# A change to a kernel

A Trainium2 kernel in Tile. Each change is traced through the code before it is run; then its result is given, and at the end why.

## The inputs

From the reference program:

~~~python
D_MODEL = 1024
BATCH = 1
SEQ = 1024
DEPTH = 2
CONV_WIDTH_MIX = D_MODEL // 2
CONV_GROUPS = 8
CONV_K = 3
DIFF_HEADS = 4
DIFF_HEAD_DIM = 64
DIFF_WIDTH = DIFF_HEADS * 2 * DIFF_HEAD_DIM
IN_WIDTH = 3 * CONV_WIDTH_MIX + 3 * DIFF_WIDTH
SPLITS = [CONV_WIDTH_MIX, 2 * CONV_WIDTH_MIX, 3 * CONV_WIDTH_MIX,
          3 * CONV_WIDTH_MIX + DIFF_WIDTH, 3 * CONV_WIDTH_MIX + 2 * DIFF_WIDTH]
Q_BLOCK = 128
ROPE_THETA = 10000.0
SUBLN_EPS = 1e-5
RWKV_HEAD = 64
RWKV_HEADS = D_MODEL // RWKV_HEAD
LORA_DECAY = 64
LORA_AAA = 64
LORA_MV = 32
LORA_GATE = 160
GN_EPS = 64e-5
D_FF = 2816
FFN_CONV_K = 3
DN_ALPHA = (2 * DEPTH) ** 0.25
DN_BETA = (8 * DEPTH) ** -0.25
LN_EPS = 1e-5
N_EVEN = (DEPTH + 1) // 2
N_ODD = DEPTH // 2
kernel_name = 'hybrid_shortconv_diffattn_rwkv7_deepnorm'
~~~

The reference program's inputs, by name, type and shape:

~~~text
x: float32 [1, 1024, 1024]
ev_w_in: float32 [1, 1024, 3072]
ev_conv_w: float32 [1, 3, 512]
ev_lam_q1: float32 [1, 64]
ev_lam_k1: float32 [1, 64]
ev_lam_q2: float32 [1, 64]
ev_lam_k2: float32 [1, 64]
ev_subln_g: float32 [1, 128]
ev_w_out: float32 [1, 1024, 1024]
rw_mix: float32 [1, 6, 1024]
rw_w_r: float32 [1, 1024, 1024]
rw_w_k: float32 [1, 1024, 1024]
rw_w_v: float32 [1, 1024, 1024]
rw_w_o: float32 [1, 1024, 1024]
rw_w0: float32 [1, 1024]
rw_w1: float32 [1, 1024, 64]
rw_w2: float32 [1, 64, 1024]
rw_a0: float32 [1, 1024]
rw_a1: float32 [1, 1024, 64]
rw_a2: float32 [1, 64, 1024]
rw_g1: float32 [1, 1024, 160]
rw_g2: float32 [1, 160, 1024]
rw_k_k: float32 [1, 1024]
rw_k_a: float32 [1, 1024]
rw_r_k: float32 [1, 16, 64]
rw_gn_g: float32 [1, 1024]
rw_gn_b: float32 [1, 1024]
rw_v0: float32 [0, 1024]
rw_v1: float32 [0, 1024, 32]
rw_v2: float32 [0, 32, 1024]
ffn_w_up: float32 [2, 1024, 5632]
ffn_conv_w: float32 [2, 3, 5632]
ffn_conv_b: float32 [2, 5632]
ffn_w_down: float32 [2, 2816, 1024]
ln1_g: float32 [2, 1024]
ln1_b: float32 [2, 1024]
ln2_g: float32 [2, 1024]
ln2_b: float32 [2, 1024]
~~~

## The kernel

This version passes the check below. Parts that the changes do not touch are left out, as marked.

~~~python
import math
from contextlib import ExitStack
import numpy as np
import concourse.bass as bass
import concourse.tile as tile
from concourse import mybir
from concourse._compat import with_exitstack
F32 = mybir.dt.float32
F32R = mybir.dt.float32r
AF = mybir.ActivationFunctionType
ALU = mybir.AluOpType
AX = mybir.AxisListType
P = 128
T = 1024
D = 1024
KT = D // P
FF = 2816
NC = FF // P
ALPHA = 4.0 ** 0.25
LN_EPS = 1e-5
GN_EPS = 64e-5
SUB_EPS = 1e-5
LAM_INIT = 0.8 - 0.6 * math.exp(-0.0)
DECAY_C = math.exp(-0.5)
NEG = -1.0e30
AHEAD = 1500
# ... lines 27 to 36 left out
NPAR = _n
class Kern:
    def __init__(self, ctx, tc, ins, out):
        self.ctx, self.tc, self.nc = ctx, tc, tc.nc
        self.ins, self.out = ins, out
        nc = self.nc
        self.uid = 0
        self.pu = ctx.enter_context(tc.tile_pool(name="pu", bufs=40))
        self.pw = ctx.enter_context(tc.tile_pool(name="pw", bufs=6))
        self.pr = ctx.enter_context(tc.tile_pool(name="pr", bufs=2))
        self.ph = ctx.enter_context(tc.tile_pool(name="ph", bufs=2))
        self.ps = ctx.enter_context(tc.tile_pool(name="ps", bufs=4))
        self.pc = ctx.enter_context(tc.tile_pool(name="pc", bufs=1))
        self.pA = ctx.enter_context(tc.tile_pool(name="pA", bufs=2, space=bass.MemoryType.PSUM))
        self.pB = ctx.enter_context(tc.tile_pool(name="pB", bufs=4, space=bass.MemoryType.PSUM))
        self.pd = ctx.enter_context(tc.tile_pool(name="pd", bufs=1, space=bass.MemoryType.DRAM))
        self.par = self.pc.tile([P, NPAR], F32, name="par")
        nc.sync.dma_start(self.par, ins["par"])
        self.ident = self.pc.tile([P, P], F32, name="ident")
        nc.sync.dma_start(self.ident, ins["ident"])
        self.mhalf = self.pc.tile([P, 16], F32, name="mhalf")
        nc.vector.memset(self.mhalf, -0.5)
    def nm(self, s):
        self.uid += 1
        return f"{s}_{self.uid}"
    def U(self, s="u", dt=F32, shape=(P, 1024)):
        return self.pu.tile(list(shape), dt, tag="u", name=self.nm(s))
    def W(self, s="w", dt=F32R):
        return self.pw.tile([P, 1024], dt, tag="w", name=self.nm(s))
    def RAW(self, s="raw"):
        return self.pr.tile([P, 1024], F32, tag="raw", name=self.nm(s))
    def H(self, s="h"):
        return self.ph.tile([P, 512], F32, tag="h", name=self.nm(s))
    def S(self, w, s="s", tag=None, bufs=None):
        kw = {"bufs": bufs} if bufs else {}
        return self.ps.tile([P, w], F32, tag=tag or f"s{w}", name=self.nm(s), **kw)
    def A(self, s="psA"):
        return self.pA.tile([P, 1024], F32, tag="A", name=self.nm(s))
    def B(self, s="psB"):
        return self.pB.tile([P, 512], F32, tag="B", name=self.nm(s))
    def pc_(self, name, i=0):
        o, w = _cols[name]
        return self.par[:, o + i:o + i + 1]
    def split(self, raw, hi, lo):
        self.nc.scalar.copy(hi, raw)
        self.nc.vector.tensor_sub(lo, raw, hi.bitcast(F32))
    def load_split(self, src, alloc, s="w"):
        raw = self.RAW()
        self.nc.sync.dma_start(raw, src)
        hi, lo = alloc(s + "h", F32R), alloc(s + "l", F32R)
        self.split(raw, hi, lo)
        return hi, lo
    def mm3(self, ps, ah, al, bh, bl, first, last):
        nc = self.nc
        nc.tensor.matmul(ps, ah, bh, start=first, stop=False)
        nc.tensor.matmul(ps, ah, bl, start=False, stop=False)
        nc.tensor.matmul(ps, al, bh, start=False, stop=last)
    def split_half(self, src, s="x"):
        t = self.U(s, F32R)
        self.nc.scalar.copy(t[:, :512], src)
        self.nc.vector.tensor_sub(t[:, 512:], src, t[:, :512].bitcast(F32))
        return t
    def col_tile(self, ps, wh, wl, xs, h):
        for kt in range(KT):
            ks = slice(kt * P, kt * P + P)
            x = xs[h][kt]
            self.mm3(ps, wh[:, ks], wl[:, ks], x[:, :512], x[:, 512:], kt == 0, kt == KT - 1)
    def ln_stats(self, r):
        nc = self.nc
        st = self.S(12, "bst")
        for j in range(2):
            nc.vector.bn_stats(st[:, j * 6:j * 6 + 6], r[:, j * 512:j * 512 + 512])
        mv = self.S(2, "mv")
        nc.vector.bn_aggr(mv, st)
        rs = self.S(1, "rstd")
        nc.gpsimd.tensor_scalar(rs, mv[:, 1:2], 1.0, LN_EPS, ALU.mult, ALU.add)
        nc.gpsimd.tensor_tensor(rs, rs, self.mhalf[:, 0:1], op=ALU.pow)
        return mv, rs
    def ln_norm(self, r):
        mv, rs = self.ln_stats(r)
        self.nc.vector.tensor_scalar(r, r, mv[:, 0:1], rs, ALU.subtract, ALU.mult)
        return r
    def bc_row(self, src_row, scale=None):
        t = self.U("bc")
        self.nc.sync.dma_start(t, src_row.broadcast_to([P, D]))
        if scale is not None:
            self.nc.gpsimd.tensor_scalar(t, t, scale, 0.0, ALU.mult, ALU.add)
        return t
    def ln_affine(self, dst, z, gbc, bbc, eng):
        eng.tensor_tensor(dst, z, gbc, op=ALU.mult)
        eng.tensor_tensor(dst, dst, bbc, op=ALU.add)
    def to_channels(self, zs, half, gname, bname, xs=None, xf=None):
        nc = self.nc
        hs = slice(half * 512, half * 512 + 512)
        for kt in range(KT):
# ... lines 132 to 223 left out
    def mixer0(self):
        nc, ins = self.nc, self.ins
        xs = [[], []]
        for kt in range(KT):
# ... lines 228 to 233 left out
        mneg = self.pc.tile([P, P], F32, tag="sq", name="mneg")
        ones = self.pc.tile([P, 1], F32, name="ones")
# ... lines 236 to 239 left out
        subg = self.pc.tile([P, 1], F32, name="subg")
# ... lines 241 to 244 left out
        lam = self.pc.tile([P, 4], F32, name="lam")
# ... lines 246 to 254 left out
        vt = {}
        ya, yb = [None] * 4, [None] * 4
        def proj_half(w, h):
            ps = self.B("pj")
            self.col_tile(ps, w[0], w[1], xs, h)
            return ps
# ... lines 261 to 319 left out
        def softmax_tile(hd, i, ats, sub):
            L = (i + 1) * P
# ... lines 322 to 325 left out
            for m in range(2):
# ... lines 327 to 329 left out
                for c0 in range(0, L, 512):
                    cs = slice(c0, min(c0 + 512, L))
                    self.mm3(ps[:, cs], qh[ms, qs], ql[ms, qs], kh[ms, cs], kl[ms, cs], True, True)
                nc.vector.tensor_add(ps[:, i * P:L], ps[:, i * P:L], mneg)
                mx = self.S(1, "mx")
                nc.vector.tensor_reduce(mx, ps[:, :L], axis=AX.X, op=ALU.max, negate=True)
                p = self.U("p")
                nc.scalar.activation(p[:, :L], ps[:, :L], AF.Exp, bias=mx, accum_out=zz[:, m:m + 1])
# ... lines 338 to 340 left out
            nc.vector.tensor_mul(rz[:, 1:2], rz[:, 1:2], lam[:, 3:4])
            nc.vector.tensor_scalar(pm[1][:, :L], pm[1][:, :L], rz[:, 1:2], None, ALU.mult)
            nc.vector.scalar_tensor_tensor(pm[0][:, :L], pm[0][:, :L], rz[:, 0:1], pm[1][:, :L], ALU.mult, ALU.subtract)
            for g in range((i + 4) // 4):
                n = min(4, i + 1 - g * 4)
                ps = self.B("at")
                for j in range(n):
                    nc.tensor.transpose(ps[:, j * P:j * P + P], pm[0][:, (g * 4 + j) * P:(g * 4 + j + 1) * P], self.ident)
                psv = ps.rearrange("p (j q) -> p j q", q=P)[:, :n, :]
                hv = ats[0][g].rearrange("p (j q) -> p j q", q=256)[:, :n, sub * P:sub * P + P]
                lv = ats[1][g].rearrange("p (j q) -> p j q", q=256)[:, :n, sub * P:sub * P + P]
                nc.scalar.copy(hv, psv)
                nc.vector.tensor_sub(lv, psv, hv.bitcast(F32))
        def attention(hd, pump):
            ot = self.U("ot")
            yb[hd] = ot
            for qp in range(4):
                ng = (2 * qp + 1) // 4 + 1
                ats = ([self.U("ath", F32R) for _ in range(ng)], [self.U("atl", F32R) for _ in range(ng)])
                for sub in range(2):
                    softmax_tile(hd, 2 * qp + sub, ats, sub)
                    pump()
                vh, vl = vt[hd]
                ps = self.B("oT")
                nj = 2 * qp + 2
                for j in range(nj):
# ... lines 367 to 369 left out
                    self.mm3(ps[:, o:256], vh[:, js], vl[:, js], ats[0][g][:, b + o:b + 256], ats[1][g][:, b + o:b + 256], j == 0, j == nj - 1)
                nc.scalar.copy(ot[:, qp * 256:qp * 256 + 256], ps[:, :256])
            sq = self.U("sq")
            nc.scalar.activation(sq, ot, AF.Square)
            ps = self.B("ss")
            for t in range(8):
                nc.tensor.matmul(ps[:, t:t + 1], sq[:, t * P:t * P + P], ones, start=True, stop=True)
            rs = self.S(8, "rs")
            nc.vector.tensor_scalar(rs, ps[:, :8], 1.0 / P, SUB_EPS, ALU.mult, ALU.add)
            nc.gpsimd.tensor_tensor(rs, rs, self.mhalf[:, :8], op=ALU.pow)
            for h in range(2):
                ps = self.B("rb")
                for j in range(4):
                    t = h * 4 + j
                    nc.tensor.transpose(ps[:, j * P:j * P + P], rs[:, t:t + 1].broadcast_to([P, P]), self.ident)
                hs = slice(h * 512, h * 512 + 512)
                nc.vector.scalar_tensor_tensor(ot[:, hs], ot[:, hs], subg, ps, ALU.mult, ALU.mult)
        def seq(*gens):
            for g in gens:
                yield from g
        def run_all(g):
            for _ in g:
                pass
        run_all(seq(qk_unit(0, 0), qk_unit(0, 1), v_unit(0)))
        for hd in range(4):
            if hd < 3:
                fill = seq(qk_unit(hd + 1, 0), qk_unit(hd + 1, 1), v_unit(hd + 1), conv_unit(hd))
            else:
                fill = seq(conv_unit(3))
            attention(hd, lambda: (next(fill, None), next(fill, None)))
            run_all(fill)
        return self.token_operand(ya + yb)
    def token_operand(self, fs):
        ys = [[self.split_half(f[:, h * 512:h * 512 + 512], "y") for f in fs] for h in range(2)]
        def get(kt, t):
            y, o = ys[t // 4][kt], (t % 4) * P
            return y[:, o:o + P], y[:, 512 + o:512 + o + P]
        return get
    def rwkv(self, xf):
        nc, ins = self.nc, self.ins
        pc, pd = self.pc, self.pd
        par = self.par
        mixo = _cols["mix"][0]
        der = pc.tile([P, 80], F32, name="der")
        nc.vector.tensor_scalar(der[:, 0:48], par[:, mixo:mixo + 48], -1.0, 1.0, ALU.mult, ALU.add)
        for i, n in enumerate(("w0", "a0", "ka")):
            o = _cols[n][0]
            nc.vector.tensor_scalar(der[:, 48 + 8 * i:56 + 8 * i], par[:, o:o + 8], 0.5, 0.0, ALU.mult, ALU.add)
        nc.vector.tensor_scalar(der[:, 72:80], der[:, 64:72], -1.0, 1.0, ALU.mult, ALU.add)
        onem = lambda i: der[:, i:i + 1]
        hw0, ha0, hka, omk = (lambda c: der[:, 48 + c:49 + c]), (lambda c: der[:, 56 + c:57 + c]), (lambda c: der[:, 64 + c:65 + c]), (lambda c: der[:, 72 + c:73 + c])
        ind = pc.tile([P, 2], F32, name="ind")
        nc.sync.dma_start(ind, ins["ind"])
        blk = pc.tile([P, P], F32, tag="sq", name="blk")
        nc.sync.dma_start(blk, ins["blk"])
        msk = pc.tile([P, P], F32, name="msk")
        nc.sync.dma_start(msk, ins["msk"])
        gc = pc.tile([P, 2, 2, 2, 16], F32, name="gc")
        gateS = [pd.tile([4, P, T], F32, name=f"gateS{i}") for i in range(2)]
        rTS = [pd.tile([P, T], F32, name=f"rTS{i}") for i in range(8)]
        vTS = [pd.tile([P, T], F32, name=f"vTS{i}") for i in range(8)]
        bvS = [pd.tile([4, P, T], F32, name=f"bvS{i}") for i in range(2)]
        vS = pd.tile([8, P, D], F32, name="vS")
        kS = [[pd.tile([4, P, 2, 512], F32, name=f"kS{q}_{i}") for i in range(2)] for q in range(4)]
        def variant(i, kt):
            xm = self.U("xm")
            nc.scalar.activation(xm, xf[kt], AF.Identity, scale=onem(i * 8 + kt))
            nc.vector.scalar_tensor_tensor(xm[:, 1:], xf[kt][:, :T - 1], self.pc_("mix", i * 8 + kt), xm[:, 1:], ALU.mult, ALU.add)
            return xm
        def lora1(i, js):
            pss = []
            lws = []
            for j in js:
                lw = self.W("lw", F32)
                nc.sync.dma_start(lw, ins["lo1"][j])
                lws.append(lw)
                pss.append(self.A("lo"))
            for kt in range(KT):
                xm = variant(i, kt)
                for lw, ps in zip(lws, pss):
                    for h in range(2):
                        hs = slice(h * 512, h * 512 + 512)
                        nc.tensor.matmul(ps[:, hs], lw[:, kt * P:kt * P + P], xm[:, hs], start=kt == 0, stop=kt == KT - 1)
            return pss
        ga, gb = lora1(5, (2, 3))
        gf = self.U("gf")
        nc.scalar.activation(gf, ga, AF.Tanh, scale=0.5)
        nc.vector.tensor_scalar(gf, gf, 0.5, 0.5, ALU.mult, ALU.add)
        gah, gal = self.U("gah", F32R), self.U("gal", F32R)
        self.split(gf, gah, gal)
        gf2 = self.U("gf2")
        nc.scalar.activation(gf2, gb, AF.Tanh, scale=0.5)
        nc.vector.tensor_scalar(gf2, gf2, 0.5, 0.5, ALU.mult, ALU.add)
        gst, tmp = self.U("gst", F32R), self.U("gtmp", F32R)
        nc.scalar.copy(tmp, gf2)
        nc.scalar.copy(gst, gf2)
        nc.vector.tensor_sub(gst[32:64, :], gf2[32:64, :], tmp[32:64, :].bitcast(F32))
        w2a = self.load_split(ins["lo2"][2], self.W, "g2")
        raw = self.RAW()
        nc.sync.dma_start(raw, ins["lo2"][3])
        w2b, tmp = self.W("g2b"), self.W("g2t")
        nc.scalar.copy(tmp, raw)
        nc.scalar.copy(w2b[0:64, :], raw[0:64, :])
        nc.vector.tensor_sub(w2b[64:96, :], raw[64:96, :], tmp[64:96, :].bitcast(F32))
        for ct in range(8):
            cs = slice(ct * P, ct * P + P)
            ps = self.A("gt")
            for h in range(2):
                hs = slice(h * 512, h * 512 + 512)
                nc.tensor.matmul(ps[:, hs], w2a[0][:, cs], gah[:, hs], start=True, stop=False)
                nc.tensor.matmul(ps[:, hs], w2a[0][:, cs], gal[:, hs], start=False, stop=False)
                nc.tensor.matmul(ps[:, hs], w2a[1][:, cs], gah[:, hs], start=False, stop=False)
                nc.tensor.matmul(ps[:, hs], w2b[0:96, cs], gst[0:96, hs], start=False, stop=True)
            g = self.U("gate")
            nc.scalar.copy(g, ps)
            nc.sync.dma_start(gateS[ct // 4][ct % 4], g)
        def project(i, w, evac):
            xs = [[], []]
            for kt in range(KT):
                xm = variant(i, kt)
                for h in range(2):
                    xs[h].append(self.split_half(xm[:, h * 512:h * 512 + 512], "xv"))
            for ct in range(8):
                wh, wl = self.load_split(w[ct], self.W, "wp")
                ps = self.A("pr")
                for h in range(2):
                    self.col_tile(ps[:, h * 512:h * 512 + 512], wh, wl, xs, h)
                evac(ct, ps)
        def v_evac(ct, ps):
            f = self.U("vT")
            nc.scalar.copy(f, ps)
            nc.sync.dma_start(vTS[ct], f)
            o = self.U("vtok")
            for h in range(2):
                pt = self.B("vt")
                for j in range(4):
                    nc.tensor.transpose(pt[:, j * P:j * P + P], f[:, (h * 4 + j) * P:(h * 4 + j + 1) * P], self.ident)
                nc.scalar.copy(o[:, h * 512:h * 512 + 512], pt)
            nc.sync.dma_start(vS[:, :, ct * P:ct * P + P].rearrange("t p c -> p t c"), o.rearrange("p (t c) -> p t c", c=P))
        project(3, ins["wv"], v_evac)
        def r_evac(ct, ps):
            f = self.U("rT")
            nc.scalar.copy(f, ps)
            nc.sync.dma_start(rTS[ct], f)
        project(0, ins["wr"], r_evac)
        hid = self.U("hidlo", F32R)
        (wps,) = lora1(1, (0,))
        th = self.U("th")
        nc.scalar.activation(th, wps, AF.Tanh)
        whi = self.U("whi", F32R)
        nc.scalar.copy(whi, th)
        nc.vector.tensor_sub(hid[0:64, :], th[0:64, :], whi[0:64, :].bitcast(F32))
        (aps,) = lora1(4, (1,))
        ahi = self.U("ahi", F32R)
        nc.scalar.copy(ahi, aps)
        nc.vector.tensor_sub(hid[64:128, :], aps[64:128, :], ahi[64:128, :].bitcast(F32))
        def lora2_w(j, lo_first):
            raw = self.RAW()
            nc.sync.dma_start(raw, ins["lo2"][j])
            st, tmp = self.U("l2s", F32R), self.U("l2t", F32R)
            hi, lo = (slice(64, 128), slice(0, 64)) if lo_first else (slice(0, 64), slice(64, 128))
            nc.scalar.copy(tmp, raw)
            nc.scalar.copy(st[hi, :], raw[hi, :])
            nc.vector.tensor_sub(st[lo, :], raw[lo, :], tmp[lo, :].bitcast(F32))
            return st
        w2s = lora2_w(0, False)
        a2s = lora2_w(1, True)
        cmask = self.U("cmask")
        nc.sync.dma_start(cmask, ins["cmask"].broadcast_to([P, T]))
# ... lines 539 to 543 left out
        def lora2(st, rows, hi, cs):
            pss = []
            for h in range(2):
                hs = slice(h * 512, h * 512 + 512)
                ps = self.B("l2")
                nc.tensor.matmul(ps, st[:, cs], hi[:, hs], start=True, stop=False)
                nc.tensor.matmul(ps, st[rows, cs], hid[rows, hs], start=False, stop=True)
                pss.append(ps)
            return pss
        def k_evac(ct, psk):
            cs = slice(ct * P, ct * P + P)
            kk, sq, kp = self.U("kk"), self.U("sq"), self.U("kp")
            nc.scalar.activation(kk, psk, AF.Identity, scale=self.pc_("kk", ct))
            nc.scalar.activation(sq, kk, AF.Square)
            psa = lora2(a2s, slice(64, 128), ahi, cs)
            ta = self.U("ta")
            for h in range(2):
                nc.scalar.activation(ta[:, h * 512:h * 512 + 512], psa[h], AF.Tanh, scale=0.5, bias=ha0(ct))
            nc.scalar.activation(kp, ta, AF.Identity, scale=hka(ct), bias=omk(ct))
            nc.vector.tensor_mul(kp, kp, psk)
            psw = lora2(w2s, slice(0, 64), whi, cs)
            e1 = self.U("e1")
            e2 = self.U("e2")
            for h in range(2):
                nc.scalar.activation(e1[:, h * 512:h * 512 + 512], psw[h], AF.Tanh, scale=0.5, bias=hw0(ct))
            nc.gpsimd.tensor_scalar(e1, e1, 0.5, 0.5, ALU.mult, ALU.add)
            nc.vector.tensor_tensor_scan(e2, cmask, e1, 0.0, ALU.mult, ALU.add)
            nc.scalar.activation(e1, e2, AF.Exp, scale=-DECAY_C)
            nc.scalar.activation(e2, e2, AF.Exp, scale=DECAY_C)
            for hd in range(2):
                nc.scalar.copy(gc[half(ct % 4 // 2), ct // 4, ct % 2, hd, :], ch(e1)[hd * 64:hd * 64 + 64, :, 63])
            pss = self.B("ss")
            for t in range(8):
                nc.tensor.matmul(pss[:, 2 * t:2 * t + 2], sq[:, t * P:t * P + P], ind, start=True, stop=True)
            rs = self.S(16, "krs")
            nc.vector.tensor_scalar(rs, pss[:, :16], 1e-24, None, ALU.max)
            nc.gpsimd.tensor_tensor(rs, rs, self.mhalf, op=ALU.pow)
            yield
            rx = self.U("rx")
            nc.gpsimd.tensor_scalar(rx.rearrange("p (h o) -> p h o", o=64), rs.rearrange("p (h o) -> p h o", o=1).broadcast_to([P, 16, 64]), 1.0, 0.0, ALU.mult, ALU.add)
            for h in range(2):
                pt = self.B("kb")
                for j in range(4):
                    t = h * 4 + j
                    nc.tensor.transpose(pt[:, j * P:j * P + P], rx[:, t * P:t * P + P], self.ident)
                hs = slice(h * 512, h * 512 + 512)
                nc.vector.tensor_mul(kk[:, hs], kk[:, hs], pt)
            rT = self.U("rT")
            nc.sync.dma_start(rT, rTS[ct])
            ar = [self.U("ar") for _ in range(2)]
            for h in range(2):
                hs = slice(h * 512, h * 512 + 512)
                av, kv, ev = qac(ar[h]), qc(kk[:, hs]), qc(e1[:, hs])
                for q in range(2):
                    nc.vector.scalar_tensor_tensor(av[:, q, 0, :, 1:], kv[:, q, :, 1:], -1.0, ev[:, q, :, :63], ALU.mult, ALU.mult)
                nc.vector.tensor_scalar(av[:, :, 0, :, 0], kv[:, :, :, 0], -1.0, None, ALU.mult)
                nc.vector.tensor_mul(ar[h].rearrange("p (q a s) -> p q a s", q=2, a=2)[:, :, 1, :], rT[:, hs].rearrange("p (q s) -> p q s", q=2), e1[:, hs].rearrange("p (q s) -> p q s", q=2))
            nc.vector.scalar_tensor_tensor(ta, ta, 1.0, kk, ALU.add, ALU.mult)
            bk = [self.U("bk") for _ in range(2)]
            for h in range(2):
                hs = slice(h * 512, h * 512 + 512)
                bv_ = ch2(bk[h])
                fb = ct % 4 // 2
                nc.vector.scalar_tensor_tensor(bv_[:, :, fb, :], ch(ta[:, hs]), 0.5, ch(e2[:, hs]), ALU.mult, ALU.mult)
                nc.vector.tensor_mul(bv_[:, :, 1 - fb, :], ch(kp[:, hs]), ch(e2[:, hs]))
            for h in range(2):
                for qq in range(2):
                    q = 2 * h + qq
                    for o, src in ((0, ar[h]), (1, bk[h])):
                        nc.sync.dma_start(kS[q][ct // 4][ct % 4, :, o], src[:, qq * 512:qq * 512 + 512])
            nc.vector.scalar_tensor_tensor(kp, kp, self.pc_("rk", ct), rT, ALU.mult, ALU.mult)
            yield
            vf = self.U("vf")
            nc.sync.dma_start(vf, vTS[ct])
            for h in range(2):
                hs = slice(h * 512, h * 512 + 512)
                pt = self.B("bo")
                nc.tensor.matmul(pt, blk, kp[:, hs], start=True, stop=True)
                nc.vector.tensor_mul(vf[:, hs], vf[:, hs], pt)
            nc.sync.dma_start(bvS[ct // 4][ct % 4], vf)
        parts = []
        def k_step(ct, psk):
            if parts:
                next(parts[-1])
            parts.append(k_evac(ct, psk))
            next(parts[-1])
            if ct:
                next(parts[-2], None)
        project(2, ins["wk"], k_step)
        for _ in parts[-1]:
            pass
        ST = pc.tile([P, 2, 256], F32, name="ST")
        nc.gpsimd.memset(ST, 0.0)
        YS = [[pd.tile([P, 1024], F32, name=f"YS{q}_{i}") for i in range(2)] for q in range(4)]
        mbc = [msk[:, j * 64:j * 64 + 64].rearrange("p (o b t) -> p o b t", o=1, b=1).broadcast_to([P, 2, 2, 64]) for j in range(2)]
        Z = [self.W("z", F32) for _ in range(2)]
        for z in Z:
            nc.gpsimd.memset(z, 0.0)
        def prepare1(q, g, u):
            XS, AR, BKT = [], [], []
            tD = pd.tile([2, 32, 32, 32], F32, name=self.nm("tD"))
            for j in range(4):
                s, i = j // 2, j % 2
                if i == 0:
                    xs, ar, bt = self.U("xs"), self.U("ar"), self.U("bkt")
                    bk = self.W("bk", F32)
                    nc.sync.dma_start(bk.rearrange("p (i c) -> p i c", i=2), kS[q][g][2 * s:2 * s + 2, :, 1, :].rearrange("i p c -> p i c"))
                z = Z[i]
                for hd in range(2):
                    nc.sync.dma_start(z[half(hd), hd * 512:hd * 512 + 512], kS[q][g][j, half(hd), 0, :])
                zv = z.rearrange("p (n c t) -> p n c t", n=4, t=64)
                xd, ad = (t[:, i * 512:i * 512 + 512].rearrange("p (h c t) -> p h c t", h=2, t=64) for t in (xs, ar))
                for d in range(2):
                    ps = self.B("am")
                    for c in (2 * d, 2 * d + 1):
                        o = (c - 2 * d) * 256
                        nc.tensor.matmul(ps[:, o:o + 256].rearrange("p (n t) -> p n t", n=4), bk[:, i * 512 + c * P:i * 512 + c * P + P], zv[:, :, c, :], start=True, stop=True)
                    pv = ps.rearrange("p (c h a t) -> p h c a t", c=2, h=2, a=2)
                    cs = slice(2 * d, 2 * d + 2)
                    nc.vector.tensor_mul(xd[:, :, cs], pv[:, :, :, 0, :], mbc[0])
                    nc.scalar.copy(ad[:, :, cs], pv[:, :, :, 1, :])
                    nc.gpsimd.tensor_tensor(ad[:, :, cs], ad[:, :, cs], mbc[1], op=ALU.mult)
                pt = self.B("bt")
                for c in range(4):
                    nc.tensor.transpose(pt[:, c * P:c * P + P], bk[:, i * 512 + c * P:i * 512 + c * P + P], self.ident)
                nc.scalar.copy(bt[:, i * 512:i * 512 + 512], pt)
                if i == 1:
                    xv = xs.rearrange("p (h t) -> p h t", t=64)
# ... lines 672 to 675 left out
                    BKT.append(bt)
                yield
            u["XS"], u["AR"], u["BKT"] = XS, AR, BKT
            G = self.U("G")
            tDf = tD.rearrange("b h s t -> (b h) (s t)")
            nc.sync.dma_start(G[0:64, :], tDf)
            nc.sync.dma_start(G[64:128, :], tDf)
            yield
            R = self.W("R", F32)
            Gv = G.rearrange("p (s t) -> p s t", t=32)
# ... lines 686 to 688 left out
            for r in range(1, 31):
# ... lines 690 to 694 left out
                if r in (8, 16):
                    yield
            for pa in range(2):
                nc.vector.memset(R[half(pa), :512][:, pa::34], 1.0)
            nc.vector.tensor_copy(G[:, :512].rearrange("p (t j) -> p t j", j=16), Rv.rearrange("p j t -> p t j"))
            tT = pd.tile([2, 32, 16, 2, 32], F32, name=self.nm("tT"))
            tU = pd.tile([32, 32, 32], F32, name=self.nm("tU"))
# ... lines 702 to 704 left out
            u["tT"], u["tU"] = tT, tU
            yield
        def prepare2(q, g, u):
            XS, tT, tU = u["XS"], u["tT"], u["tU"]
            TT = self.U("TT")
            tv = TT.rearrange("p (h t) -> p h t", t=64)
            for s in range(2):
                nc.gpsimd.memset(tv[64 * s + 32:64 * s + 64, :, 0:32], 0.0)
                for b in range(2):
                    nc.sync.dma_start(tv[64 * s + 32 * b:64 * s + 32 * b + 32, :, b * 32:b * 32 + 32],
                                      tT[b, s * 16:s * 16 + 16].rearrange("h j a t -> (j a) h t"))
                nc.sync.dma_start(XS[s].rearrange("p (h t) -> p h t", t=64)[s * 64:s * 64 + 32, :, 0:32],
                                  tU[s * 16:s * 16 + 16].rearrange("h t j -> t h j"))
            u["TT"] = TT
            yield
            pt = self.B("mg")
            pm = self.H("pm")
            lo = [slice(64 * s, 64 * s + 32) for s in range(2)]
            hi = [slice(64 * s + 32, 64 * s + 64) for s in range(2)]
            for h in range(16):
                for s in range(2):
                    a = XS[s][:, h * 64:h * 64 + 64]
                    nc.tensor.matmul(pt[hi[s], h * 32:h * 32 + 32], a[lo[s], 32:64], a[lo[s], 0:32], start=True, stop=True)
            for s in range(2):
                nc.vector.tensor_copy(pm[hi[s], :].rearrange("p (h j a) -> p h j a", a=2, j=16), pt[hi[s], :512].rearrange("p (h a j) -> p h j a", a=2, j=16))
            yield
            pt = self.B("mg")
            for h in range(16):
                for s in range(2):
                    nc.tensor.matmul(pt[lo[s], h * 32:h * 32 + 32], pm[hi[s], h * 32:h * 32 + 32], TT[hi[s], h * 64 + 32:h * 64 + 64], start=True, stop=True)
            for s in range(2):
                nc.scalar.copy(tv[lo[s], :, 32:64], pt[lo[s], :].rearrange("p (h t) -> p h t", t=32))
            yield
            XV = []
            RB = self.U("rb")
            for s in range(2):
                pairs = kS[q][g][2 * s:2 * s + 2, :, 0, :].rearrange("i (h p) t -> p (i h) t", h=2)
                nc.sync.dma_start(XS[s][half(s), :].rearrange("p (n t) -> p n t", n=4), pairs[:, :, 0:256])
                xv = self.U("xv")
                nc.sync.dma_start(xv[half(1 - s), :].rearrange("p (c v) -> p c v", c=4),
                                  vS[2 * q:2 * q + 2, :, g * 512 + s * 256:g * 512 + s * 256 + 256].rearrange("t (a s) v -> s (t a) v", a=2))
                nc.sync.dma_start(RB[half(s), :].rearrange("p (n t) -> p n t", n=4), pairs[:, :, 256:512])
                XV.append(xv)
            u["XV"], u["RB"] = XV, RB
            yield
        hot = lambda: self.tc.high_priority(AHEAD)
        heads = [(n, s, half(s), ((n // 2) * 8 + (n % 2) * 4) * 64, (n // 2) * 512 + (n % 2) * 64) for n in range(4) for s in range(2)]
        def chunks(work, pump):
            ps_ = self.A("sq")
            po_ = self.B("po")
            at = []
            for w, (i, c) in enumerate(work):
                (q, g), u = units[i], U_[i]
                if c == 0:
                    u["O"] = self.U("O")
                    for s in range(2):
                        nc.scalar.copy(u["XV"][s][half(s), 0:256], ST[half(s), g, :])
                at.append((q, g, u, c, ps_[:, w * 512:w * 512 + 512], po_[:, w * 256:w * 256 + 256]))
            xss = []
            with hot():
                for q, g, u, c, ps, po in at:
                    for n, s, F, o, _ in heads:
                        nc.tensor.matmul(ps[F, n * 64:n * 64 + 64], u["XS"][s][:, o + c * 64:o + c * 64 + 64], u["XV"][s][:, c * 256 + n * 64:c * 256 + n * 64 + 64], start=True, stop=True)
                    xs = self.S(256, "xs")
                    nc.scalar.copy(xs, ps[:, 0:256])
                    xss.append(xs)
            for w, (q, g, u, c, ps, po) in enumerate(at):
                for n, s, F, _, _ in heads:
                    nc.tensor.matmul(po[F, n * 64:n * 64 + 64], u["RB"][F, n * 256 + c * 64:n * 256 + c * 64 + 64], u["XV"][s][F, c * 256 + n * 64:c * 256 + n * 64 + 64], start=w == 0 and n == 0, stop=False)
            pump()
            with hot():
                for (q, g, u, c, ps, po), xs in zip(at, xss):
                    for n, s, F, o, _ in heads:
                        nc.tensor.matmul(ps[F, 256 + n * 64:320 + n * 64], u["TT"][F, o + c * 64:o + c * 64 + 64], xs[F, n * 64:n * 64 + 64], start=True, stop=True)
                    for s in range(2):
                        nc.scalar.copy(u["XV"][s][half(s), c * 256:c * 256 + 256], ps[half(s), 256:512])
            pump()
            with hot():
                for q, g, u, c, ps, po in at:
                    if q == 3 and c == 3:
                        continue
                    for n, s, F, _, o in heads:
                        nc.tensor.matmul(ps[F, n * 64:n * 64 + 64], u["BKT"][s][:, o + c * P:o + c * P + 64], u["XV"][s][:, c * 256 + n * 64:c * 256 + n * 64 + 64], start=True, stop=True)
                    sm = self.S(256, "sm")
                    nc.vector.tensor_add(sm, ps[:, 0:256], ST[:, g, :])
                    gv = lambda F: gc[F, g, :, :, 4 * q + c:4 * q + c + 1].rearrange("p a h o -> p (a h) o").broadcast_to([F.stop - F.start, 4, 64])
                    v4 = lambda ap: ap.rearrange("p (n v) -> p n v", v=64)
                    if c < 3:
                        for s in range(2):
                            F = half(s)
# ... lines 795 to 798 left out
            for w, (q, g, u, c, ps, po) in enumerate(at):
                for n, s, F, o, _ in heads:
                    nc.tensor.matmul(po[F, n * 64:n * 64 + 64], u["AR"][s][:, o + c * 64:o + c * 64 + 64], u["XV"][s][:, c * 256 + n * 64:c * 256 + n * 64 + 64], start=False, stop=w == len(at) - 1 and n == 3)
            for q, g, u, c, ps, po in at:
                nc.scalar.copy(u["O"][:, c * 256:c * 256 + 256], po)
            pump()
        def finish(q, g, O):
            bv, gt = self.RAW("bv"), self.RAW("gt")
            for t, src in ((bv, bvS), (gt, gateS)):
                nc.sync.dma_start(t.rearrange("p (i t) -> p i t", i=4), src[g][:, :, q * 256:q * 256 + 256].rearrange("i p t -> p i t"))
            Ov = O.rearrange("p (h v) -> p h v", v=64)
            mu = self.S(16, "gmu")
            nc.vector.tensor_reduce(mu, Ov, axis=AX.X, op=ALU.add)
            nc.vector.tensor_scalar(mu, mu, 1.0 / 64, None, ALU.mult)
            bc = lambda t: t.rearrange("p (h o) -> p h o", o=1).broadcast_to([P, 16, 64])
            nc.gpsimd.tensor_tensor(Ov, Ov, bc(mu), op=ALU.subtract)
            yield
            Y = self.W("Y", F32)
            nc.scalar.activation(Y, O, AF.Square)
            vr = self.S(16, "gvr")
            nc.vector.tensor_reduce(vr, Y.rearrange("p (h v) -> p h v", v=64), axis=AX.X, op=ALU.add)
            nc.vector.tensor_scalar(vr, vr, 1.0 / 64, GN_EPS, ALU.mult, ALU.add)
            nc.gpsimd.tensor_tensor(vr, vr, self.mhalf, op=ALU.pow)
            nc.gpsimd.tensor_tensor(Ov, Ov, bc(vr), op=ALU.mult)
            yield
            for i in range(2):
                pt = self.B("yt")
                for c in range(4):
                    nc.tensor.transpose(pt[:, c * P:c * P + P], O[:, c * 256 + i * P:c * 256 + i * P + P], self.ident)
                for s in range(2):
                    pr = 2 * s + i
                    kt = 4 * g + pr
                    nc.scalar.activation(Y[:, pr * 256:pr * 256 + 256].rearrange("p (c t) -> p c t", t=64), pt.rearrange("p (c s t) -> p c s t", s=2, t=64)[:, :, s, :],
                                         AF.Identity, scale=self.pc_("gng", kt), bias=self.pc_("gnb", kt))
                yield
            nc.gpsimd.tensor_tensor(Y, Y, bv, op=ALU.add)
            nc.gpsimd.tensor_tensor(Y, Y, gt, op=ALU.mult)
            nc.sync.dma_start(YS[q][g], Y)
            yield
        def drain(gen, n=1000, box=None):
            for _ in range(n):
                try:
                    next(gen)
                except StopIteration as e:
                    return e.value
        units = [(q, g) for q in range(4) for g in range(2)]
        n_u = len(units)
        U_ = [{} for _ in range(n_u)]
        none = iter(())
        p1 = lambda i: prepare1(*units[i], U_[i]) if i < n_u else none
        p2 = lambda i: prepare2(*units[i], U_[i]) if i < n_u else none
        drain(p1(0))
        drain(p2(0))
        drain(p1(1))
        tail = none
        for i in range(n_u + 1):
            g1, g2, tl = p1(i + 2), p2(i + 1), tail
            count = [0]
            def pump():
                p = count[0]
                count[0] += 1
                if p in (0, 4, 5, 6):
                    drain(g2, 1)
                drain(g1, 1)
                if p in (0, 2, 4, 5, 7):
                    drain(tl, 1)
            for h in range(2):
                chunks(([(i - 1, 2 + h)] if i else []) + ([(i, h)] if i < n_u else []), pump)
            drain(tl)
            drain(g2)
            drain(g1)
            tail = finish(*units[i - 1], U_[i - 1]["O"]) if i else none
        drain(tail)
        hl = [[self.load_split(YS[q][g], self.U, "yh") for g in range(2)] for q in range(4)]
        def get(kt, t):
            h, l = hl[t // 2][kt // 4]
            o = (kt % 4) * 256 + (t % 2) * P
            return h[:, o:o + P], l[:, o:o + P]
        return get
def build(tc, ins, out, stop=None):
    with ExitStack() as ctx:
        k = Kern(ctx, tc, ins, out)
        nc = k.nc
        def res_tail(alpha, tail):
            def f(t, r, dh, ps):
                ds_ = slice(dh * 512, dh * 512 + 512)
                nc.vector.scalar_tensor_tensor(r[:, ds_], r[:, ds_], alpha, ps, ALU.mult, ALU.add)
                if dh == 1:
                    tail(t, r)
            return f
# ... lines 889 to 901 left out
        r1["spill"] = [k.pd.tile([P, D], F32, name=f"resS{t}") for t in range(8)]
        k.ffn(0, r0["xs"], r0["acc"], tail)
        y1 = k.rwkv(r1["xf"])
        tail, r2 = k.make_tail("l2g", "l2b", (ins["lng"][2:3, :], ins["lnb"][2:3, :]), "hl")
        k.out_proj(ins["wo"], y1, r1["spill"], res_tail(1.0, tail))
        if stop == "m1":
            for t in range(8):
                nc.sync.dma_start(out[t * P:t * P + P, :], r2["acc"][t])
            return
        tail, _ = k.make_tail(None, None, (ins["lng"][3:4, :], ins["lnb"][3:4, :]), "out")
        k.ffn(1, r2["xs"], r2["acc"], tail)
def pack(inputs):
# ... lines 914 to 916 left out
    o["x"] = np.ascontiguousarray(x)
    o["xT"] = np.ascontiguousarray(x.T).reshape(KT, P, T)
    def cols(w):
        n = w.shape[1] // P
        return np.ascontiguousarray(w.reshape(KT, P, n, P).transpose(2, 1, 0, 3)).reshape(n, P, KT * P)
    o["win"] = cols(f["ev_w_in"][0])
    o["wout"] = np.ascontiguousarray(f["ev_w_out"][0]).reshape(KT, P, D)
    o["wup"] = np.stack([cols(f["ffn_w_up"][l]) for l in range(2)])
    o["wdn"] = np.ascontiguousarray(f["ffn_w_down"]).reshape(2, NC, P, D)
    for n, s in (("wr", "rw_w_r"), ("wk", "rw_w_k"), ("wv", "rw_w_v")):
        o[n] = cols(f[s][0])
    o["wo"] = np.ascontiguousarray(f["rw_w_o"][0]).reshape(KT, P, D)
    def lo1(w, reps):
        w = np.concatenate([w] * reps, axis=1)
        w = np.concatenate([w, w[:, :P - w.shape[1]]], axis=1) if w.shape[1] < P else w
        return np.ascontiguousarray(w.reshape(KT, P, P).transpose(1, 0, 2)).reshape(P, KT * P)
    g1, g2 = f["rw_g1"][0], f["rw_g2"][0]
    o["lo1"] = np.stack([lo1(f["rw_w1"][0], 2), lo1(f["rw_a1"][0], 2), lo1(g1[:, :P], 1), lo1(g1[:, P:], 4)])
# ... lines 935 to 937 left out
    def put(name, a):
        a = np.asarray(a).reshape(-1, P).T
        c, w = _cols[name]
        assert a.shape[1] == w, (name, a.shape)
        par[:, c:c + w] = a
    put("conv", f["ev_conv_w"][0])
    put("subg", f["ev_subln_g"][0])
    for l in range(2):
        put(f"f{l}w", f["ffn_conv_w"][l])
        put(f"f{l}b", f["ffn_conv_b"][l])
    put("mix", f["rw_mix"][0])
    for n, s in (("w0", "rw_w0"), ("a0", "rw_a0"), ("kk", "rw_k_k"), ("ka", "rw_k_a"), ("rk", "rw_r_k"),
                 ("gng", "rw_gn_g"), ("gnb", "rw_gn_b")):
# ... lines 951 to 957 left out
    o["par"] = par
    o["lam"] = np.stack([f["ev_lam_q1"][0], f["ev_lam_k1"][0], f["ev_lam_q2"][0], f["ev_lam_k2"][0]])[None]
    o["ident"] = np.eye(P, dtype=np.float32)
    pw = (10000.0 ** (np.arange(0, 64, 2) / 64.0)).astype(np.float32)
    inv = np.float32(1.0) / pw
# ... lines 963 to 974 left out
def kernel(**inputs):
    import concourse.bacc as bacc
    from concourse.bass_utils import run_bass_kernel_spmd
    arrays = pack(inputs)
    nc = bacc.Bacc("TRN2", target_bir_lowering=False, num_devices=1)
    ins = {n: nc.dram_tensor(n, a.shape, mybir.dt.from_np(a.dtype), kind="ExternalInput").ap() for n, a in arrays.items()}
    out = nc.dram_tensor("out", (T, D), F32, kind="ExternalOutput").ap()
    with tile.TileContext(nc) as tc:
        build(tc, ins, out)
    r = run_bass_kernel_spmd(nc, [arrays], core_ids=[0])
    return r.results[0]["out"].reshape(1, T, D)
~~~

## The check

Each version is built for the chip and then run in the instruction-level simulator with its race detector on. The run must end, and the outputs must be finite and agree with the reference within bounds. A version can fail by a data race, a semaphore race, a deadlock, NaN or inf, wrong values, a read of memory that it has not written, or a refusal by the build. The simulator fills memory that was never written with NaN and refuses most reads of bytes that still belong to an earlier tile. Tile gives a tile its slot at its first write; tiles of one tag take their slots in the order in which the code first writes them, while other ready work may be reordered; a deadlock over slots is found when the kernel is built. The race detector takes semaphore waits and drains, with what follows from them, as order. Queue order serves between TensorE's matmuls and transposes, except in the row-tile case below; on another engine it does not order a compute instruction's write after an earlier compute instruction's read, whatever the distance. It also counts as data races, when nothing orders them, two engines on one PSUM bank and 32-partition quadrant, reads included; two matmuls from different row tiles of one tiling mode into one bank and quadrant; and two Pool instructions in which different Q7 cores both read or both write the same 16 partitions, the cores being counted from each operand's start partition. A wait on an engine's compute instruction covers its earlier compute instructions. Most reads of SBUF or PSUM bytes last written under another tensor's name are refused, padding included.

## Change 1, to the kernel above

~~~diff
--- before.py
+++ after.py
@@ -427,14 +427,21 @@
         gc = pc.tile([P, 2, 2, 2, 16], F32, name="gc")
         gateS = [pd.tile([4, P, T], F32, name=f"gateS{i}") for i in range(2)]
         rTS = [pd.tile([P, T], F32, name=f"rTS{i}") for i in range(8)]
-        vTS = [pd.tile([P, T], F32, name=f"vTS{i}") for i in range(8)]
+        boS = [pd.tile([P, T], F32, name=f"boS{i}") for i in range(8)]
+        xfS = [pd.tile([P, T], F32, name=f"xfS{i}") for i in range(8)]
+        for kt in range(KT):
+            nc.sync.dma_start(xfS[kt], xf[kt])
         bvS = [pd.tile([4, P, T], F32, name=f"bvS{i}") for i in range(2)]
-        vS = pd.tile([8, P, D], F32, name="vS")
+        vS = [pd.tile([8, P, 512], F32, name=f"vS{i}") for i in range(2)]
         kS = [[pd.tile([4, P, 2, 512], F32, name=f"kS{q}_{i}") for i in range(2)] for q in range(4)]
         def variant(i, kt):
             xm = self.U("xm")
-            nc.scalar.activation(xm, xf[kt], AF.Identity, scale=onem(i * 8 + kt))
-            nc.vector.scalar_tensor_tensor(xm[:, 1:], xf[kt][:, :T - 1], self.pc_("mix", i * 8 + kt), xm[:, 1:], ALU.mult, ALU.add)
+            x = xf[kt]
+            if i == 3:
+                x = self.U("xf")
+                nc.sync.dma_start(x, xfS[kt])
+            nc.scalar.activation(xm, x, AF.Identity, scale=onem(i * 8 + kt))
+            nc.vector.scalar_tensor_tensor(xm[:, 1:], x[:, :T - 1], self.pc_("mix", i * 8 + kt), xm[:, 1:], ALU.mult, ALU.add)
             return xm
         def lora1(i, js):
             pss = []
@@ -495,23 +502,13 @@
                 for h in range(2):
                     self.col_tile(ps[:, h * 512:h * 512 + 512], wh, wl, xs, h)
                 evac(ct, ps)
-        def v_evac(ct, ps):
-            f = self.U("vT")
-            nc.scalar.copy(f, ps)
-            nc.sync.dma_start(vTS[ct], f)
-            o = self.U("vtok")
-            for h in range(2):
-                pt = self.B("vt")
-                for j in range(4):
-                    nc.tensor.transpose(pt[:, j * P:j * P + P], f[:, (h * 4 + j) * P:(h * 4 + j + 1) * P], self.ident)
-                nc.scalar.copy(o[:, h * 512:h * 512 + 512], pt)
-            nc.sync.dma_start(vS[:, :, ct * P:ct * P + P].rearrange("t p c -> p t c"), o.rearrange("p (t c) -> p t c", c=P))
-        project(3, ins["wv"], v_evac)
+                yield
         def r_evac(ct, ps):
             f = self.U("rT")
             nc.scalar.copy(f, ps)
             nc.sync.dma_start(rTS[ct], f)
-        project(0, ins["wr"], r_evac)
+        for _ in project(0, ins["wr"], r_evac):
+            pass
         hid = self.U("hidlo", F32R)
         (wps,) = lora1(1, (0,))
         th = self.U("th")
@@ -612,26 +609,36 @@
                     for o, src in ((0, ar[h]), (1, bk[h])):
                         nc.sync.dma_start(kS[q][ct // 4][ct % 4, :, o], src[:, qq * 512:qq * 512 + 512])
             nc.vector.scalar_tensor_tensor(kp, kp, self.pc_("rk", ct), rT, ALU.mult, ALU.mult)
-            yield
-            vf = self.U("vf")
-            nc.sync.dma_start(vf, vTS[ct])
-            for h in range(2):
-                hs = slice(h * 512, h * 512 + 512)
-                pt = self.B("bo")
-                nc.tensor.matmul(pt, blk, kp[:, hs], start=True, stop=True)
-                nc.vector.tensor_mul(vf[:, hs], vf[:, hs], pt)
-            nc.sync.dma_start(bvS[ct // 4][ct % 4], vf)
+            nc.sync.dma_start(boS[ct], kp)
+            yield
         parts = []
         def k_step(ct, psk):
             if parts:
                 next(parts[-1])
             parts.append(k_evac(ct, psk))
             next(parts[-1])
-            if ct:
-                next(parts[-2], None)
-        project(2, ins["wk"], k_step)
-        for _ in parts[-1]:
+        for _ in project(2, ins["wk"], k_step):
             pass
+        next(parts[-1])
+        def v_evac(ct, ps):
+            f = self.U("vT")
+            nc.scalar.copy(f, ps)
+            bv = self.U("bv")
+            nc.sync.dma_start(bv, boS[ct])
+            o = self.U("vtok")
+            for h in range(2):
+                hs = slice(h * 512, h * 512 + 512)
+                pt = self.B("vt")
+                for j in range(4):
+                    nc.tensor.transpose(pt[:, j * P:j * P + P], f[:, (h * 4 + j) * P:(h * 4 + j + 1) * P], self.ident)
+                nc.scalar.copy(o[:, hs], pt)
+            nc.sync.dma_start(vS[ct // 4][:, :, ct % 4 * P:ct % 4 * P + P].rearrange("t p c -> p t c"), o.rearrange("p (t c) -> p t c", c=P))
+            for h in range(2):
+                hs = slice(h * 512, h * 512 + 512)
+                pt = self.B("bo")
+                nc.tensor.matmul(pt, blk, bv[:, hs], start=True, stop=True)
+                nc.vector.tensor_mul(bv[:, hs], f[:, hs], pt)
+            nc.sync.dma_start(bvS[ct // 4][ct % 4], bv)
         ST = pc.tile([P, 2, 256], F32, name="ST")
         nc.gpsimd.memset(ST, 0.0)
         YS = [[pd.tile([P, 1024], F32, name=f"YS{q}_{i}") for i in range(2)] for q in range(4)]
@@ -742,7 +749,7 @@
                 nc.sync.dma_start(XS[s][half(s), :].rearrange("p (n t) -> p n t", n=4), pairs[:, :, 0:256])
                 xv = self.U("xv")
                 nc.sync.dma_start(xv[half(1 - s), :].rearrange("p (c v) -> p c v", c=4),
-                                  vS[2 * q:2 * q + 2, :, g * 512 + s * 256:g * 512 + s * 256 + 256].rearrange("t (a s) v -> s (t a) v", a=2))
+                                  vS[g][2 * q:2 * q + 2, :, s * 256:s * 256 + 256].rearrange("t (a s) v -> s (t a) v", a=2))
                 nc.sync.dma_start(RB[half(s), :].rearrange("p (n t) -> p n t", n=4), pairs[:, :, 256:512])
                 XV.append(xv)
             u["XV"], u["RB"] = XV, RB
@@ -847,9 +854,15 @@
         none = iter(())
         p1 = lambda i: prepare1(*units[i], U_[i]) if i < n_u else none
         p2 = lambda i: prepare2(*units[i], U_[i]) if i < n_u else none
-        drain(p1(0))
-        drain(p2(0))
-        drain(p1(1))
+        def chain(*gens):
+            for gen in gens:
+                yield from gen
+        pre = chain(p1(0), p2(0), p1(1))
+        vgen = project(3, ins["wv"], v_evac)
+        for ct in range(4):
+            drain(vgen, 1)
+            drain(pre, 3)
+        drain(pre)
         tail = none
         for i in range(n_u + 1):
             g1, g2, tl = p1(i + 2), p2(i + 1), tail
@@ -857,6 +870,8 @@
             def pump():
                 p = count[0]
                 count[0] += 1
+                if p % 2 == 0:
+                    drain(vgen, 1)
                 if p in (0, 4, 5, 6):
                     drain(g2, 1)
                 drain(g1, 1)
~~~

### Trace

**1. The diff, hunk by hunk.**
- DRAM tiles: `vTS` goes, `boS` and `xfS` (8 each) arrive, and `vS` is split into two [8, P, 512] tiles.
- `variant`: for i == 3, x is reloaded from `xfS` into a "u" tile.
- `project` becomes a generator yielding after each ct. The wv projection leaves its early place and the wr one is exhausted at once.
- `k_evac`: the third part goes and kp is stored to `boS[ct]`. `v_evac` moves below it and now makes `bvS`, using "u" tiles f, bv, o.
- `prepare2` reads `vS[g]`.
- Driver: `vgen` is interleaved with `pre`, and `pump` drains it at even p.

**2. Are the new DRAM reads written first?** `k_step` advances the previous part to its second yield, past `nc.sync.dma_start(boS[ct], kp)`. The added `next(parts[-1])` does the same for ct = 7. `v_evac` reads `boS[ct]` only later, in code order, and Tile makes the wait. `xfS[kt]` is stored before any `variant(3, ...)`. The product v · (blk · kp) is unchanged. These close.

**3. Does unit 0 find its half of vS?** `prepare1` yields 4 times over j, once after G, twice in the r loop and once at the end: 8. `prepare2` yields 4 times. Step 12 of `pre` is therefore the XV load of unit 0 (q=0, g=0), which reads `vS[0]`, that is ct 0..3. In trip ct = 3 of the prelude, `drain(vgen, 1)` runs ct 3 before `drain(pre, 3)` runs steps 10..12. The load follows its writes.

**4. Does unit 1 find `vS[1]`, ct 4..7?** The printed part of `chunks` has three `pump()` calls, but it is partly left out. The constants resolve the count. `p in (0, 4, 5, 6)` matches the 4 yields of `prepare2`, `(0, 2, 4, 5, 7)` matches the 5 yields of `finish`, and 8 pumps match `prepare1`. So p runs 0..7 per trip of i. In i = 0, `vgen` runs ct 4, 5, 6, 7 at p = 0, 2, 4, 6. The XV load of unit 1 is step 4 of `g2`, at p = 6, after `drain(vgen, 1)` in the same pump. This closes, subject to the unseen call.

**5. New operands.** `tensor_mul(bv[:, hs], f[:, hs], pt)` has one PSUM input, within the Trainium skill's limit for VectorE. The bo matmul reads SBUF and fills one 512-column fp32 bank. "A" takes 2 × 2 banks and "B" 4, eight in all, unchanged. Legal.

**6. How long do the xv tiles live?** `project` builds `xs` with 8 × 2 = 16 `split_half` tiles of tag "u". Each is read by `col_tile` for every ct, so all 16 stay until the ct 7 matmuls. These now stand in code at i = 0, p = 6. The tag has `bufs=40`. Is there room for the units as well?

**7. Live "u" tiles through i = 0.**
- Before the loop: unit 0 holds XS 2, AR 2, BKT 2, TT 1, XV 2, RB 1 = 10. Unit 1 holds XS, AR, BKT = 6. With 16 xv: 32.
- `u["O"] = self.U("O")` for unit 0: 33.
- p = 0: ct 4 uses f, bv, o (36, back to 33). `g2` takes TT (34). `g1` at j = 0 takes xs, ar, bt of unit 2 (37).
- p = 1: j = 1, none new.
- p = 2: ct 5 uses three, exactly 40, then back to 37. `g1` at j = 2 takes three more: 40.
- p = 3: j = 3, none new.
- p = 4: ct 6 asks for f, bv, o with 40 live: 16 xv, 11 of unit 0, 7 of unit 1, 6 of unit 2.

Unit 0 is then at c = 1. Its XS, AR, BKT, TT, XV and RB are all read again at c = 2 and 3 in i = 1, and its O is still written there. Nothing of the 40 has had its last reader. The same holds with three pumps per chunk, since j = 0..3 and ct 6 fall at the same p.

**8. Can reordering free a slot?** A count above 40 in code order is not by itself a cycle, for ready work may run ahead. Units 0, 1 and 2 cannot be released first: their remaining reads need "sq" of i = 1 or later, which comes behind `pr` of ct 7 in tag "A", and tiles of one tag are first written in order. The only candidates are the xv tiles, if the ct 7 matmuls can run before `nc.scalar.copy(f, ps)` of ct 6.
- PSUM: `pr` of ct 7 needs an "A" slot. `pr` of ct 6 is held by the copy into f, but the "sq" tile of c = 1 ends with its chunk, which needs no new "u" tile. This is not a block.
- Weights: `wp` of ct 7 is tag "w". The "w" order at p = 4..6 is wp of ct 6, then `R = self.W("R", F32)` of unit 2 (p = 5), then wp of ct 7 (p = 6). So R must be first written before wp of ct 7.

**9. What does the first write of R need?** Lines 686 to 688 are left out, as are 690 to 694. The printed lines around them constrain the contents. `for r in range(1, 31)` starts at 1, and the diagonal is set only afterwards by `memset(R[half(pa), :512][:, pa::34], 1.0)`. A substitution that skips r = 0 and lacks the diagonal must start with the entries of the strict triangle already in R, and these come from `Gv`. That makes the first write of R most likely a copy out of G. A plain memset there would be an escape, but it fits the loop bounds poorly.

G is a "u" tile first written at p = 4, step 5 of `g1`, after f, bv, o of ct 6 in code. It cannot take a slot ahead of them.

**10. The cycle.** f of ct 6 waits for an xv release. The xv tiles wait for the ct 7 matmuls. Those wait for wp of ct 7, which comes behind R in tag "w". R waits for G, and G stands behind f in tag "u". Each wait rests on slot order, so the scheduler has no other ready work to break it.

**11. Was the old loop within 40?** In a steady trip at p = 3: 11 (unit i−1) + 11 (unit i) + 1 (O under `finish`) + 7 + 6 = 36. From p = 4, XS and RB of unit i−1 have had their last reads at c = 3, making room for G, XV and RB. The old loop fits; the 16 held xv tiles do not, and i = 0 has no retiring unit to offset them.

**12. Remaining places.** Tag "w" at its fullest has Z 2, R 1 and wp 2 = 5 of 6 in i = 0. `finish` reads `bvS[0]` in i = 1, after all its writes. No race or unwritten read appears.

**13. Weighing.** The data order is well arranged; the fault is slot demand at i = 0, p = 4, 43 tiles for 40 slots. The forecast is a slot deadlock found at the build. The doubt lies in the unprinted first write of R, which could let ct 7 run ahead.

Verdict before the run: it deadlocks (chance of passing: 24 in 100).

### Result

The version deadlocked.

~~~text
DeadlockException: Deadlock detected!
Tile gt_1925_12760 (needed by I-12762, InstDMACopy from kernel.py::815) is waiting for a slot of tag 'raw' of pool 'pr' (bufs=2); all of that tag's slots are held by bv_1924_12759, raw_1849_12068.
Tile vT_1836_11927 (needed by I-11928, InstTensorCopy from kernel.py::625) is waiting for a slot of tag 'u' of pool 'pu' (bufs=40); all of that tag's slots are held by O_1782_11535, TT_1737_11194, TT_1795_11636, ar_1692_10866, ar_1702_10913, ar_1757_11365, ar_1767_11412, ar_1798_11647, ar_1820_11797, bkt_1693_10867, bkt_1703_10914, bkt_1758_11366, bkt_1768_11413, bkt_1799_11648, bkt_1821_11798, rb_1752_11354, xs_1691_10865, xs_1701_10912, xs_1756_11364, xs_1766_11411, xs_1797_11646, xs_1819_11796, xv_1649_10701, xv_1650_10704, xv_1653_10712, xv_1654_10715, xv_1657_10723, xv_1658_10726, xv_1661 [cut]
If the tiles on a line above must be live at the same time, raise bufs= for their tag or give some of them another tag.
  line 997, in kernel: with tile.TileContext(nc) as tc:
~~~

## Trying a fix

Step 7 found it. `vT_1836_11927` is `f` of ct 6 at p = 4, refused by the forty "u" slots; the printed list, cut inside the xv names, agrees with that count. The 'raw' line is likely a follower. One repair is to release the sixteen xv tiles before unit 2 fills the tag.

~~~diff
--- before.py
+++ after.py
@@ -860,5 +860,5 @@
         pre = chain(p1(0), p2(0), p1(1))
         vgen = project(3, ins["wv"], v_evac)
-        for ct in range(4):
+        for ct in range(7):
             drain(vgen, 1)
             drain(pre, 3)
~~~

Seven projection trips now mix with the 20 steps of `pre`. The "u" peak there is 16 xv, 10, 6, G and three evacuation tiles: 36. Unit 0's XV load still follows ct 3. Only ct 7 stays in `pump`, at p = 0, again with 36 live; then all xv tiles end. There "A" holds "sq" and "pr", exactly two. The risk is a left-out tile or a fault that the deadlock hid; both look small. Chance of passing: 86 in 100.

The patched version passed the check.

The run confirms that 40 "u" slots now suffice, and it bears out the forecast; it tests neither the left-out first write of `R` nor the reading of the "raw" line, and the patched version was not run on a chip. The patch cures the fault, giving up the overlap of ct 4 to 6 with the pumps.

## Why change 1 failed

The deciding rule is in the stated check: a tile takes its slot at its first write, and tiles of one tag are first written in code order. So a tile that finds no slot also bars every later tile of its tag, and it needs the last reader of an earlier one to run without any tile barred behind it.

Before the change the wv projection ran to its end before the first `prepare1`, so its operands were gone when the units took their slots. The patched version leaves only ct 7 inside the loop, ahead of unit 2's first tile. Its last matmuls then depend on nothing that waits for a "u" slot.

On a chip. The build stops while the instructions are being ordered, so no program exists and nothing reaches a chip.

The trace in hindsight. Steps 6 to 8 decided it, and their counts hold: the message shows the stall where step 7 puts it, and step 13's 43 tiles for 40 slots recounts.

Step 12 is false where it says "`finish` reads `bvS[0]` in i = 1". `tail` is set to `finish` of unit 0 at the end of i = 1, so its first step runs in i = 2. The ordering conclusion stands. Step 10's "Each wait rests on slot order" is too broad: `R` waits for the data in `G`, and the `xv` wait for their last readers, the ct 7 matmuls; only the places behind `R` in "w" and behind `f` in "u" rest on slot order.

Step 4 rested on a left-out fourth `pump()` per `chunks`, step 9 on a guess at the first write of `R`. The result settles the deadlock; no visible line of the message names the "w" link of step 10. The pass of the patched version bears out the slot count, since it moves the projection's trips and leaves `R` and `G` as they were.

To carry over. When work is spread through a pipeline that shares its tile tag, add the tiles it holds until its last step to the pipeline's live tiles at each point. Where the sum passes the tag's slots, check whether the last readers of some held tile can run ahead of the first tile that finds no slot.
